# A change to a kernel

A Trainium2 kernel in Tile. Each change is traced through the code before it is run; then its result is given, and at the end why.

## The inputs

From the reference program:

~~~python
D_MODEL = 1024
BATCH = 1
SEQ = 1024
DEPTH = 2
HEAD_DIM = 64
N_HEADS_GDN = D_MODEL // 2 // HEAD_DIM
N_HEADS_RWKV = D_MODEL // 2 // HEAD_DIM
W_GDN = N_HEADS_GDN * HEAD_DIM
W_RWKV = N_HEADS_RWKV * HEAD_DIM
CONV_WIDTH = 4
GDN_CHUNK = 64
RWKV_DECAY_LORA = 64
RWKV_ICLR_LORA = 64
RWKV_GATE_LORA = 128
RWKV_GN_EPS = 64e-5
RWKV_IN = 3 * W_RWKV + RWKV_DECAY_LORA + RWKV_ICLR_LORA + RWKV_GATE_LORA
AB_IN = 4 * W_GDN + 2 * N_HEADS_GDN + RWKV_IN
AB_SPLITS = [3 * W_GDN, 4 * W_GDN, 4 * W_GDN + N_HEADS_GDN, 4 * W_GDN + 2 * N_HEADS_GDN]
RWKV_SPLITS = [W_RWKV, 2 * W_RWKV, 3 * W_RWKV, 3 * W_RWKV + RWKV_DECAY_LORA,
               3 * W_RWKV + RWKV_DECAY_LORA + RWKV_ICLR_LORA]
N_HEADS_RET = 8
RET_KEY_DIM = D_MODEL // N_HEADS_RET
RET_VAL_DIM = 2 * RET_KEY_DIM
W_RET_V = N_HEADS_RET * RET_VAL_DIM
RET_IN = 2 * D_MODEL + 2 * W_RET_V
RET_SPLITS = [D_MODEL, 2 * D_MODEL, 2 * D_MODEL + W_RET_V]
RET_CHUNK = 128
RET_GN_EPS = 1e-6
D_FF = 4 * D_MODEL
~~~

The reference program's inputs, by name, type and shape:

~~~text
x: float32 [1, 1024, 1024]
norm_mix_pre: float32 [2, 1024]
norm_mix_post: float32 [2, 1024]
norm_mlp_pre: float32 [2, 1024]
norm_mlp_post: float32 [2, 1024]
mlp_w_up: float32 [2, 1024, 4096]
mlp_w_down: float32 [2, 4096, 1024]
ab_w_in: float32 [1, 1024, 3856]
gdn_conv_w: float32 [1, 4, 1536]
gdn_a_log: float32 [1, 8]
gdn_dt_bias: float32 [1, 8]
gdn_norm_w: float32 [1, 64]
rwkv_mu: float32 [1, 1792]
rwkv_w0: float32 [1, 512]
rwkv_w2: float32 [1, 64, 512]
rwkv_a0: float32 [1, 512]
rwkv_a2: float32 [1, 64, 512]
rwkv_g2: float32 [1, 128, 512]
rwkv_k_k: float32 [1, 512]
rwkv_k_a: float32 [1, 512]
rwkv_r_k: float32 [1, 8, 64]
rwkv_ln_w: float32 [1, 512]
rwkv_ln_b: float32 [1, 512]
ab_w_out: float32 [1, 1024, 1024]
ret_w_in: float32 [1, 1024, 6144]
ret_gn_w: float32 [1, 2048]
ret_w_out: float32 [1, 2048, 1024]
~~~

## The kernel

This version passes the check below. Parts that the changes do not touch are left out, as marked.

~~~python
import math
from contextlib import ExitStack
from itertools import count
import numpy as np
import concourse.bass as bass
import concourse.tile as tile
from concourse import mybir
from concourse._compat import with_exitstack
F32 = mybir.dt.float32
F32R = mybir.dt.float32r
BF16 = mybir.dt.bfloat16
I32 = mybir.dt.int32
# ... lines 13 to 16 left out
P = 128
D = 1024
T = 1024
KT = D // P
HT = 512
# ... lines 22 to 24 left out
NH_RET = 8
# ... lines 26 to 32 left out
C_SIN = C_COS + T
C_ABV = C_SIN + T
# ... lines 35 to 37 left out
class Region:
    def __init__(self, pool, *spans):
        self.pool, self.open = pool, []
        self.free = [(lo, hi) for a, b in spans for lo, hi in zip(PIECES, PIECES[1:]) if a <= lo and hi <= b]
    def area(self, bufs=1):
        return Area(self, bufs)
    def cut(self, n, dt):
        n = -(-n // 8) * 8
        fits = [o for o in self.open if o[1] == dt and o[0].shape[1] - o[2] >= n]
        if fits:
            o = min(fits, key=lambda o: o[0].shape[1] - o[2])
        else:
            lo, hi = next(f for f in self.free if 256 * (f[1] - f[0]) >= n)
            self.free.remove((lo, hi))
            o = [self.pool.tile([P, 256 * (hi - lo)], dt, tag=f"piece{lo}", name=f"piece{lo}_{next(COUNT)}"), dt, 0]
            self.open.append(o)
        o[2] += n
        return o[0][:, o[2] - n : o[2]]
class Area:
    def __init__(self, region, bufs):
        self.region, self.bufs, self.rings = region, bufs, {}
    def take(self, shape, tag, dt, bufs=None):
        n = int(np.prod(shape[1:]))
        if tag not in self.rings:
            self.rings[tag] = [self.region.cut(n, dt) for _ in range(bufs or self.bufs)]
        ring = self.rings[tag]
        buf = ring.pop(0)
        ring.append(buf)
        v = buf[:, 0:n]
        if len(shape) == 2:
            return v
        names = "abcd"[: len(shape) - 1]
        return v.rearrange(f"p ({' '.join(names)}) -> p {' '.join(names)}", **dict(zip(names, shape[1:])))
class Banks:
    def __init__(self, banks):
        self.banks = list(banks)
    def area(self, bufs):
        return Area(self, bufs)
    def cut(self, n, dt):
        return self.banks.pop(0)
@with_exitstack
def hybrid_block_kernel(
# ... lines 80 to 82 left out
    norms: bass.AP,
    mlp_w_up: bass.AP,
    mlp_w_down: bass.AP,
    ab_w_in: bass.AP,
    ab_w_out: bass.AP,
    ret_w_in: bass.AP,
    ret_w_out: bass.AP,
    vecs: bass.AP,
    gdn_a_log: bass.AP,
    gdn_dt_bias: bass.AP,
    rwkv_w2: bass.AP,
    rwkv_a2: bass.AP,
    rwkv_g2: bass.AP,
    cst: bass.AP,
    out: bass.AP,
):
    nc = tc.nc
    PE, ACT, DVE, POOL, SP = nc.tensor, nc.scalar, nc.vector, nc.gpsimd, nc.sync
    PSUM = bass.MemoryType.PSUM
    uid = [0]
    def mk(pool, shape, tag, dt=F32, **kw):
        if isinstance(pool, Area):
            return pool.take(shape, tag, dt, **kw)
        uid[0] += 1
        return pool.tile(shape, dt, tag=tag, name=f"{tag}_{uid[0]}", **kw)
    glob = ctx.enter_context(tc.tile_pool(name="glob", bufs=1))
    tiny = ctx.enter_context(tc.tile_pool(name="tiny", bufs=4))
    dram = ctx.enter_context(tc.tile_pool(name="dram", bufs=1, space=bass.MemoryType.DRAM))
    sbuf = ctx.enter_context(tc.tile_pool(name="sbuf", bufs=1))
    psum = ctx.enter_context(tc.tile_pool(name="psum", bufs=1, space=PSUM))
    banks = [mk(psum, [P, HT], f"bank{i}") for i in range(8)]
    def region(*spans):
        return Region(sbuf, *spans)
    def bank_area(*ids):
        return Banks([banks[i] for i in ids]).area(len(ids))
    def rows(ap):
        return [ap[t * P : (t + 1) * P, :] for t in range(8)]
    h1, h2, h3 = ([mk(dram, [P, D], f"h{i}_{t}") for t in range(8)] for i in (1, 2, 3))
# ... lines 121 to 126 stand in the diff
    vec = mk(glob, [P, V_N], "vec")
    def value(gen):
        while True:
            try:
                next(gen)
            except StopIteration as e:
                return e.value
    spent = [0.0]
    def mm(ps, lhsT, rhs, start, stop):
        PE.matmul(ps, lhsT, rhs, start=start, stop=stop)
        n = max(256, int(np.prod(rhs.shape[1:])) * (1 if rhs.dtype == F32R else 2))
        spent[0] += n / 2400 * (1 if rhs.dtype == F32R else 2)
    wp = [region((32, 40)).area(2), None]
    def weight_area(a, b):
        wp[1] = region((a, b)).area((b - a) // 8)
    def load_w(src, inner, parts=None, eng=DVE):
        raw = mk(wp[0], [P, D], "wr")
        SP.dma_start(raw.rearrange("p (k c) -> p k c", c=inner), src)
        return split_w(raw, inner, eng, parts)
    def split_w(raw, inner, eng=DVE, parts=None):
        hi = mk(parts or wp[1], [P, D], "wh", F32R)
        lo = mk(parts or wp[1], [P, D], "wl", F32R)
        ACT.copy(hi, raw)
        eng.tensor_tensor(out=lo, in0=raw, in1=hi, op=ALU.subtract)
        return hi.rearrange("p (k c) -> p k c", c=inner), lo.rearrange("p (k c) -> p k c", c=inner)
    def col_tile(w, c0, parts=None, eng=DVE):
        return load_w(w[:, c0 : c0 + P].rearrange("(k p) c -> p k c", p=P), P, parts, eng)
    def proj(ps, w, u):
        wh, wl = w
        for k in range(KT):
            mm(ps, wh[:, k, :], u[0][k], k == 0, False)
            mm(ps, wh[:, k, :], u[1][k], False, False)
            mm(ps, wl[:, k, :], u[0][k], False, k == KT - 1)
    def rsqrt(s, n):
        y = mk(tiny, [P, n], f"rs_y{n}")
        t = mk(tiny, [P, n], f"rs_t{n}")
        DVE.tensor_scalar(out=t.bitcast(I32), in0=s.bitcast(I32), scalar1=1, scalar2=None, op0=ALU.logical_shift_right)
        DVE.tensor_scalar(
            out=y.bitcast(I32), in0=t.bitcast(I32), scalar1=-1.0, scalar2=float(0x5F3759DF), op0=ALU.mult, op1=ALU.add
        )
        for _ in range(3):
            DVE.tensor_tensor(out=t, in0=y, in1=y, op=ALU.mult)
            DVE.scalar_tensor_tensor(out=t, in0=t, scalar=-0.5, in1=s, op0=ALU.mult, op1=ALU.mult)
            DVE.scalar_tensor_tensor(out=y, in0=t, scalar=1.5, in1=y, op0=ALU.add, op1=ALU.mult)
        return y
    def load_row(pool, ap, n, tag, **kw):
        t = mk(pool, [P, n], tag, **kw)
        SP.dma_start(t, ap.partition_broadcast(P))
        return t
    def rms(xt, junk):
        ss = mk(tiny, [P, 1], "ms")
        ACT.activation(junk, xt, AF.Square, accum_out=ss)
        r = mk(tiny, [P, 1], "mr")
        t = mk(tiny, [P, 1], "mt")
        ACT.activation(r, ss, AF.Sqrt, scale=1.0 / D, bias=eps)
        DVE.tensor_scalar(out=ss, in0=ss, scalar1=1.0 / D, scalar2=EPS, op0=ALU.mult, op1=ALU.add)
        DVE.reciprocal(r, r)
        DVE.tensor_tensor(out=t, in0=r, in1=r, op=ALU.mult)
        DVE.scalar_tensor_tensor(out=t, in0=t, scalar=-0.5, in1=ss, op0=ALU.mult, op1=ALU.mult)
        DVE.scalar_tensor_tensor(out=r, in0=t, scalar=1.5, in1=r, op0=ALU.add, op1=ALU.mult)
        return r
    def post_norm(nrm, nu, f, res, dst, t, wb, junk):
        xt = mk(nrm, [P, D], "nx")
        SP.dma_start(xt, res[t])
        u = mk(nu, [P, D], "nu", bufs=1)
        r = rms(f, u) if junk is None else None
        POOL.tensor_tensor(out=u, in0=f, in1=wb, op=ALU.mult)
        r = r or rms(f, junk)
        DVE.scalar_tensor_tensor(out=xt, in0=u, scalar=r, in1=xt, op0=ALU.mult, op1=ALU.add)
        SP.dma_start(dst[t], xt)
        return xt
    def pre_norm(u, xt, wb, psp, sink):
        r = rms(xt, u)
        DVE.scalar_tensor_tensor(out=u, in0=xt, scalar=r, in1=wb, op0=ALU.mult, op1=ALU.mult)
        yield
        for g in range(2):
            ps = mk(psp[0], [P, 4, P], psp[1])
            for j in range(4):
                k = 4 * g + j
                PE.transpose(ps[:, j, :], u[:, k * P : (k + 1) * P], ident)
            sink(g, ps)
    def pair(pool, name):
        return [[mk(pool, [P, 4, HT], f"{name}{n}{g}", F32R) for g in range(2)] for n in "HL"]
    def tiles(u):
        return [[x[k // 4][:, k % 4, :] for k in range(KT)] for x in u]
    def to_pair(u, t):
        tt = slice(t * P, t * P + P)
        def sink(g, ps):
            ACT.copy(u[0][g][:, :, tt], ps)
            DVE.tensor_tensor(out=u[1][g][:, :, tt], in0=ps, in1=u[0][g][:, :, tt], op=ALU.subtract)
        return sink
    def to_dram(stage, tag, t, **kw):
        s = mk(stage, [P, KT, P], tag, **kw)
        def sink(g, ps):
            ACT.copy(s[:, 4 * g : 4 * g + 4, :], ps)
            if g:
                SP.dma_start(ud[t // 4][:, :, t % 4 * P : t % 4 * P + P], s)
        return sink
    def load_u(u, hf):
        for q in range(4):
            raw = mk(wp[0], [P, D], "wr").rearrange("p (k t) -> p k t", k=2)
            SP.dma_start(raw, ud[hf][:, 2 * q : 2 * q + 2, :])
            k = slice(2 * (q % 2), 2 * (q % 2) + 2)
            split_act(u[0][q // 2][:, k, :], u[1][q // 2][:, k, :], raw)
    def split_act(hi, lo, y):
        ACT.copy(hi, y)
        DVE.tensor_tensor(out=lo, in0=y, in1=hi, op=ALU.subtract)
    def bc(ap, n):
        sh = list(ap.shape)
        return ap.unsqueeze(len(sh)).to_broadcast(sh + [n])
    def layer0(meanwhile):
        with ExitStack() as es:
            up = region((0, 32)).area()
# ... lines 240 to 242 left out
            ug = pair(up, "u")
            nrm = region((156, 204)).area(2)
# ... lines 245 to 255 left out
            wb = load_row(nrm, norms[0], D, "wrow", bufs=1)
# ... lines 257 to 266 left out
            def fetch():
                c0 = next(todo, None)
                if c0 is None:
                    return
                raw = mk(wp[0], [P, D], "wr")
                n = 16 if c0 == 2048 else P
                SP.dma_start(
                    raw[:, 0 : KT * n].rearrange("p (k c) -> p k c", c=n),
                    ab_w_in[:, c0 : c0 + n].rearrange("(k p) c -> p k c", p=P),
                )
                ahead.append([c0, raw])
            def ready():
                for a in ahead:
                    if len(a) == 2 and a[0] == 2048:
                        w = mk(wp[1], [P, D], "wh", F32R)[:, 0 : KT * 32].rearrange("p (k c) -> p k c", c=32)
                        raw = a[1][:, 0 : KT * 16].rearrange("p (k c) -> p k c", c=16)
# ... lines 283 to 292 left out
            for t in range(8):
                sink = to_pair(ug, t) if t < 4 else to_dram(nrm, "st", t)
# ... lines 295 to 305 left out
            us = tiles(ug)
# ... lines 307 to 368 left out
            def project(c0, steps):
                a = ahead.pop(0)
                assert a[0] == c0
                wh, wl = a[2]
# ... lines 373 to 385 left out
            def shifted(i, hf, tag, steps, bufs=None):
                ps = yield from project(2064 + P * i, steps)
                xs = mk(fm, [P, HT], tag, bufs=bufs or (4 if tag == "x" else 2))
                mu = vec[:, V_MU + i : V_MU + i + 1]
# ... lines 390 to 426 left out
            def small(hf, r):
# ... lines 428 to 440 left out
                sh = [P, NCH, 8]
# ... lines 442 to 444 left out
                tmp = mk(fm, [P, 5, NCH, 8], "kk", bufs=1)
# ... lines 446 to 486 left out
            def base_inverse(dm, r):
# ... lines 488 to 494 left out
                tmp = mk(pp, [P, 128], "Xt", bufs=1)
# ... lines 496 to 654 left out
            def rwkv_c(p, hf, r):
                par = 0
                S = S_r[p]
# ... lines 658 to 662 left out
                for j in range(NCH):
                    M3 = []
                    for hd in range(2):
                        hr = slice(64 * hd, 64 * hd + 64)
                        sl = slice(j * P, j * P + P)
# ... lines 668 to 675 left out
                    first, final = hf == 0 and j == 0, hf == 1 and j == NCH - 1
# ... lines 677 to 725 left out
                rs = rsqrt(s, 8)
# ... lines 727 to 744 left out
            def gdn_a(p, hf, sm, r):
# ... lines 746 to 802 left out
                def query2():
                    squares(1)
                    rs = rsqrt(ss.rearrange("p a b -> p (a b)"), 16)
# ... lines 806 to 820 left out
                for dst, f in ((MT, kf), (AT, qf)):
                    for hd in range(2):
                        hr = slice(64 * hd, 64 * hd + 64)
                        ps = mk(psb, [P, NCH, P], "ab")
                        for j in range(NCH):
                            sl = slice(j * P, j * P + P)
# ... lines 827 to 839 left out
            def gdn_c(p, hf, r):
                par = 1
                S = S_g[p]
# ... lines 843 to 847 left out
                for j in range(NCH):
                    first, final = hf == 0 and j == 0, hf == 1 and j == NCH - 1
# ... lines 850 to 890 left out
                DVE.tensor_scalar(out=s, in0=s, scalar1=1.0 / 64, scalar2=EPS, op0=ALU.mult, op1=ALU.add)
                rs = rsqrt(s, 8)
                DVE.tensor_tensor(out=rs, in0=rs, in1=cq, op=ALU.mult)
                DVE.tensor_tensor(
                    out=heads(O), in0=heads(O), in1=bc(rs.rearrange("p (j h) -> p j h", h=2), 64), op=ALU.mult
# ... lines 896 to 905 left out
                else:
                    SP.dma_start(yd[hf][p], y)
            sms = [{}, {}]
            last = {}
            def stage_a(kind, p, hf, r):
                if kind == 0 and p == 0:
                    if hf:
                        ug = pair(up, "u")
                        for k in range(KT):
                            raw = mk(fm, [P, HT], "x", bufs=4)
                            SP.dma_start(raw, ud[hf][:, k, :])
                            split_act(ug[0][k // 4][:, k % 4, :], ug[1][k // 4][:, k % 4, :], raw)
                            yield
                        us[:] = tiles(ug)
                    yield from small(hf, sms[hf])
                yield from (gdn_a if kind else rwkv_a)(p, hf, sms[hf], r)
            def stage_b(kind, p, hf, r):
                yield from base_inverse(r["dm"], r)
            def stage_c(kind, p, hf, r):
                yield from (gdn_c if kind else rwkv_c)(p, hf, r)
            def weave(units, stages, waits, keep):
# ... lines 927 to 931 left out
                while live or n < len(units):
                    if free and n < len(units) and n - keep in ended and (n < 2 or "go" in units[n - 2][3]):
                        live.append([now, 0, n, stages[0](*units[n])])
# ... lines 935 to 938 left out
                    _, k, i, gen = t
                    now = max(now, t[0])
                    before = spent[0]
                    wait = next(gen, gen)
                    now += spent[0] - before
                    if wait is not gen:
                        t[0] = now + (waits[k] if wait is None else wait)
# ... lines 946 to 948 left out
                    if k + 1 < len(stages):
                        live.append([max(now, t[0]), k + 1, i, stages[k + 1](*units[i])])
                    else:
                        ended.add(i)
            units = [(kind, p, hf, {}) for hf in range(2) for p in range(4) for kind in range(2)]
            weave(units, (stage_a, stage_b, stage_c), (0.3, 0.5, 3.1), 4)
            order = ((0, 1), (4, 5), (2, 6), (3, 7))
            for hf in range(2):
                yg = pair(up, "u")
                yH, yL = tiles(yg)
                for k in (k for ks in order for k in ks):
                    y = last.get((hf, k))
                    if y is None:
                        y = mk(fm, [P, HT], "x", bufs=4)
                        SP.dma_start(y, yd[hf][k])
                    split_act(yH[k], yL[k], y)
                def weights(ks, c):
                    src = ab_w_out[:, HT * c : HT * c + HT].rearrange("(k p) c -> p k c", p=P)
                    return load_w(src[:, ks[0] : ks[1] + 1 : ks[1] - ks[0]], HT)
                def part(ps, t, ks, w):
                    wh, wl = w
                    tt = slice(t * P, t * P + P)
                    for i, k in enumerate(ks):
                        mm(ps, yH[k][:, tt], wh[:, i, :], k == 0, False)
                        mm(ps, yL[k][:, tt], wh[:, i, :], False, False)
                        mm(ps, yH[k][:, tt], wl[:, i, :], False, k == 7)
                def put(ps, t, c):
                    fs = mk(fm, [P, HT], "x", bufs=4)
                    ACT.copy(fs, ps)
                    SP.dma_start(fd[4 * hf + t][:, HT * c : HT * c + HT], fs)
                for c in range(2):
                    pss = [mk(*((psj, [P, HT], "pj") if t % 2 else (psb, [P, HT], "ab"))) for t in range(4)]
                    if hf and c:
                        weight_area(40, 72)
                        ws = [(ks, weights(ks, c)) for ks in order]
                        meanwhile()
                        for t, ps in enumerate(pss):
                            for ks, w in ws:
                                part(ps, t, ks, w)
                            put(ps, t, c)
                            meanwhile()
                    else:
                        for ks in order:
                            w = weights(ks, c)
                            for t, ps in enumerate(pss):
# ... lines 994 to 1115 stand in the diff
            f = [mk(fp, [P, D], f"rf{t}") for t in range(4)]
            late.extend(f)
            psj, psc, pst = bank_area(4, 5, 6), bank_area(1, 2, 3), bank_area(7, 0)
            us = tiles(ug)
            tabs = {}
            def load_table(c, n, pool=None, off=0):
                tabs[c] = mk(pool or cp, [P, n], f"tab{c}")
                SP.dma_start(tabs[c], cst[:, c + off : c + off + n])
            load_table(C_KD, NH_RET, glob)
            load_table(C_QD, D)
            load_table(C_DEC, D)
            def table(c, i, n):
                return tabs[c][:, i : i + n]
            S = [mk(fp, [P, 256], f"S{h}") for h in range(NH_RET)]
            lg = np.log1p(-np.exp2(-5.0 - np.arange(NH_RET, dtype=np.float32))).astype(np.float32)
            def project(c0):
                w = col_tile(ret_w_in, c0)
                ps = mk(psj, [P, HT], "pj")
                proj(ps, w, us)
                return ps
            def rope(c0, hf, tag):
                ps = project(c0)
                cos, sin = tabs[C_COS], tabs[C_SIN]
                t = mk(tp, [P, HT], "ropet")
                a = mk(tp, [P, HT], tag)
                DVE.tensor_tensor(out=t[0:64], in0=ps[64:128], in1=sin[64:128], op=ALU.mult)
                DVE.tensor_tensor(out=t[64:128], in0=ps[0:64], in1=sin[0:64], op=ALU.mult)
                DVE.tensor_tensor(out=a, in0=ps, in1=cos, op=ALU.mult)
                POOL.tensor_tensor(out=a, in0=a, in1=t, op=ALU.add)
                return a
            def split(pool, shape, tag):
                return mk(pool, shape, tag + "H", F32R), mk(pool, shape, tag + "L", F32R)
            def mm3(ps, a, b, j, start, stop):
                n = j if b[0].shape[1] > 1 else 0
                mm(ps, a[0][:, j, :], b[0][:, n, :], start, False)
                mm(ps, a[1][:, j, :], b[0][:, n, :], False, False)
                mm(ps, a[0][:, j, :], b[1][:, n, :], False, stop)
            def output(h, group, by_token=False):
                def weights(cq):
                    rows_, cols = slice(256 * (h - 1), 256 * (h + 1)), slice(256 * cq, 256 * cq + 256)
                    return load_w(ret_w_out[rows_, cols].rearrange("(k p) c -> p k c", p=P), 256)
                def part(t, cq, w):
                    wh, wl = w
                    tt, cc = slice(t * P, t * P + P), slice(256 * cq, 256 * cq + 256)
                    ps = mk(psj, [P, 256], "pj")
                    for kk in range(4):
                        gH, gL = group[kk // 2]
                        mm(ps, gH[:, kk % 2, tt], wh[:, kk, :], kk == 0, False)
                        mm(ps, gL[:, kk % 2, tt], wh[:, kk, :], False, False)
                        mm(ps, gH[:, kk % 2, tt], wl[:, kk, :], False, kk == 3)
                    if h == 1:
                        ACT.copy(f[t][:, cc], ps)
                    else:
                        DVE.tensor_tensor(out=f[t][:, cc], in0=f[t][:, cc], in1=ps, op=ALU.add)
                if by_token:
                    ws = [weights(cq) for cq in range(4)]
                    for t in range(4):
                        meanwhile()
                        for cq in range(4):
                            part(t, cq, ws[cq])
# ... lines 1176 to 1181 left out
            def normed(nrm, w1, w2, t):
                xt = post_norm(nrm, nrm, f[t], h2, h3, t, w1, None)
                yield
                yield from pre_norm(f[t], xt, w2, (pst, "tr"), to_dram(nrm, "st", t, bufs=2))
            pend, steps = [], []
            def step():
                for gen in steps.pop(0) if steps else ():
                    next(gen, None)
            for hf in range(2):
# ... lines 1191 to 1193 left out
                for h in range(NH_RET):
                    q = rope(P * h, hf, "q")
                    step()
                    while behind:
                        next(behind.pop(0), None)
# ... lines 1199 to 1202 left out
                    while behind:
                        next(behind.pop(), None)
                    qd, t = split(hp, [P, NCH, P], "qd"), mk(tp, [P, NCH, P], "ropet")
                    POOL.tensor_tensor(
# ... lines 1207 to 1209 left out
                    ACT.copy(qd[0], t)
                    POOL.tensor_tensor(out=qd[1], in0=t, in1=qd[0], op=ALU.subtract)
                    pt = mk(pst, [P, NCH, P], "tr")
                    nk = NCH - hf
                    for j in range(nk):
                        PE.transpose(pt[:, j, :], k[:, j * P : (j + 1) * P], ident)
                    kd = split(hp, [P, NCH, P], "kd")
                    ACT.activation(kd[0][:, 0:nk], pt[:, 0:nk], AF.Copy, scale=table(C_KD, h, 1))
                    DVE.scalar_tensor_tensor(
                        out=kd[1][:, 0:nk], in0=pt[:, 0:nk], scalar=table(C_KD, h, 1), in1=kd[0][:, 0:nk],
                        op0=ALU.mult, op1=ALU.subtract,
                    )
                    ws = [load_w(
# ... lines 1223 to 1225 left out
                    for t2 in range(2):
                        ps = mk(psj, [P, 2, 256], "pj")
                        for t1 in range(2):
                            t = 2 * t2 + t1
                            tt = slice(t * P, t * P + P)
                            for kk in range(KT):
                                wh, wl = ws[kk // 4]
# ... lines 1233 to 1245 left out
                    for j in range(NCH):
                        sl = slice(j * P, j * P + P)
# ... lines 1248 to 1255 left out
                    st = mk(tiny, [P, NCH, 2], "st")
                    for j in range(NCH):
                        py = mk(psc, [P, 256], "pc")
                        first, last = hf == 0 and j == 0, hf == 1 and j == NCH - 1
# ... lines 1260 to 1280 left out
                    rs = rsqrt(var, NCH)
# ... lines 1282 to 1310 left out
                if hf == 0:
                    nrm = region((0, 24)).area(1)
                    w1, w2 = (load_row(nrm, norms[4 + i], D, "wrow", bufs=2) for i in (1, 2))
                    run = [normed(nrm, w1, w2, t) for t in range(4)]
                    steps = [[run[i] for i in range(n - 2, n + 1) if 0 <= i < 4] for n in range(6)]
    m = mlp(0, rows(x), h1, h2)
    layer0(lambda: next(m, None))
    ug, behind = value(m)
# ... lines 1319 to 1343 left out
    same = (idx[:, None] // 64) == (idx[None, :] // 64)
# ... lines 1345 to 1364 left out
def _layout(i):
    a = {k: np.asarray(v) for k, v in i.items()}
    norms = np.stack([a[n][layer] for layer in range(2)
# ... lines 1368 to 1370 left out
    parts = [v.reshape(-1, P).T for v in cols]
# ... lines 1372 to 1393 left out
def kernel(**inputs):
# ... lines 1395 to 1399 left out
    for name, a in _layout(inputs).items():
        a = np.ascontiguousarray(a)
        arrays[f"in_{name}_dram"] = a
        args.append(
            nc.dram_tensor(f"in_{name}_dram", a.shape, mybir.dt.from_np(a.dtype), kind="ExternalInput").ap()
        )
    args.append(nc.dram_tensor("out_0_dram", (T, D), F32, kind="ExternalOutput").ap())
# ... lines 1407 to 1410 left out
~~~

## The check

Each version is built for the chip and then run in the instruction-level simulator with its race detector on. The run must end, and the outputs must be finite and agree with the reference within bounds. A version can fail by a data race, a semaphore race, a deadlock, NaN or inf, wrong values, a read of memory that it has not written, or a refusal by the build. The simulator fills memory that was never written with NaN and refuses most reads of bytes that still belong to an earlier tile. Tile gives a tile its slot at its first write; tiles of one tag take their slots in the order in which the code first writes them, while other ready work may be reordered; a deadlock over slots is found when the kernel is built.

## Change 1, to the kernel above

~~~diff
--- before.py
+++ after.py
@@ -121,6 +121,7 @@
     fd = [mk(dram, [P, D], f"fd{t}") for t in range(8)]
     ud = [mk(dram, [P, KT, HT], f"ud{i}") for i in range(2)]
     yd = [[mk(dram, [P, HT], f"yd{hf}{k}") for k in range(KT)] for hf in range(2)]
+    hds = [{(f, t): mk(dram, [P, 4, HT], f"hd{c}{f}{t}") for f in range(2) for t in range(2)} for c in range(4)]
     ident = mk(glob, [P, P], "ident")
     eps = mk(glob, [P, 1], "eps")
     POOL.memset(eps, EPS)
@@ -994,122 +995,298 @@
                                 part(ps, t, ks, w)
                         for t, ps in enumerate(pss):
                             put(ps, t, c)
+    def split_in(area, shape, src, tag, eng=DVE):
+        hi, lo = mk(area, shape, tag + "H", F32R), mk(area, shape, tag + "L", F32R)
+        ACT.copy(hi, src)
+        eng.tensor_tensor(out=lo, in0=src, in1=hi, op=ALU.subtract)
+        return hi, lo
+    def post_norm_in(nrm, f, res, dst, t, wb, junk):
+        xt = mk(nrm, [P, D], "nx")
+        SP.dma_start(xt, res[t])
+        r = rms(f, junk)
+        POOL.tensor_tensor(out=f, in0=f, in1=wb, op=ALU.mult)
+        DVE.scalar_tensor_tensor(out=xt, in0=f, scalar=r, in1=xt, op0=ALU.mult, op1=ALU.add)
+        SP.dma_start(dst[t], xt)
+        return xt
     def mlp(layer, res, mid, dst, late=()):
         if True:
-            hp = region((0, 32)).area(4)
+            b11, b21 = ([mk(region((a, a + 16)).area(), [P, 4, HT], f"b{n}{i}", F32R) for i in "HL"]
+                        for a, n in ((140, 11), (156, 21)))
             if layer:
-                up = [region((140, 172)).area(), region((104, 136)).area()]
-                nrm, nrm2 = region((40, 64)).area(2), region((88, 104)).area(3)
-                begin = region((64, 72)).area()
+                wrow, nrm, tmp = region((24, 32)).area(2), region((32, 40)).area(2), region((172, 180)).area()
+                nfa = None
+                at = dict(t1=104, t2=120, t3=40, b22=56, t4=88)
+                ring, keep = region((180, 204)).area(6), region((16, 24)).area(2)
+                late_r = region((72, 80)).area(4)
             else:
-                up = [region((140, 172)).area(), region((172, 196), (128, 136)).area()]
-                nrm, nrm2 = region((104, 128)).area(2), region((72, 88)).area(3)
-                begin = region((88, 96)).area()
-            fp, tp = region((72, 104)).area(), region((136, 140)).area(2)
-            psu, psd, pst = bank_area(4, 5, 6, 0), bank_area(1, 2, 3), bank_area(7, 0)
+                wrow, nrm, tmp = region((32, 40)).area(2), region((180, 188)).area(2), region((24, 32)).area()
+                nfa = region((172, 180)).area(2)
+                at = dict(t1=104, t2=120, t3=188, b22=72, t4=88)
+                ring, keep = region((40, 72)).area(8), region((16, 24)).area(2)
+                late_r = region((172, 180)).area(4)
+            raws = region((0, 16)).area(2)
+            tp = region((136, 140)).area(1)
             psx = bank_area(7, 6, 5, 4)
-            ug = [pair(up[i], f"mu{i}") for i in range(2)]
-            us = [tiles(u) for u in ug]
-            wrow = nrm if layer else region((196, 204)).area(2)
+            psn = bank_area(3, 2)
+            ug = [[b11[i], b21[i]] for i in range(2)]
+            ops = {"b11": b11, "b21": b21}
+            if layer:
+                load_u(ug, 0)
             w1 = load_row(wrow, norms[4 * layer + 1], D, "wrow")
             w2 = load_row(wrow, norms[4 * layer + 2], D, "wrow")
+            def combine(t):
+                tt = slice(t % 4 * P, t % 4 * P + P)
+                sh = [P, 4, P]
+                if "t1" not in ops:
+                    for n, a in at.items():
+                        ops[n] = [mk(region((a, a + 16)).area(), [P, 4, HT], f"{n}{i}", F32R) for i in "HL"]
+                ts = {}
+                def put(n, src, eng):
+                    hi, lo = (x[:, :, tt] for x in ops[n])
+                    ACT.copy(hi, src)
+                    eng.tensor_tensor(out=lo, in0=src, in1=hi, op=ALU.subtract)
+                def sink(g, ps):
+                    if g == 0:
+                        ts["b12"] = mk(tp, sh, "b12")
+                        ts["t1"] = mk(tmp, sh, "t1")
+                        ACT.copy(ts["b12"], ps)
+                        DVE.tensor_tensor(out=ts["t1"], in0=ps, in1=b11[0][:, :, tt], op=ALU.subtract)
+                        DVE.tensor_tensor(out=ts["t1"], in0=ts["t1"], in1=b11[1][:, :, tt], op=ALU.subtract)
+                        put("t1", ts["t1"], DVE)
+                        return
+                    for n in ("t2", "t3", "t4"):
+                        ts[n] = mk(tmp, sh, n)
+                    DVE.tensor_tensor(out=ts["t2"], in0=ps, in1=ts["t1"], op=ALU.subtract)
+                    DVE.tensor_tensor(out=ts["t3"], in0=ps, in1=ts["b12"], op=ALU.subtract)
+                    put("b22", ps, DVE)
+                    put("t2", ts["t2"], DVE)
+                    POOL.tensor_tensor(out=ts["t4"], in0=b21[0][:, :, tt], in1=ts["t2"], op=ALU.subtract)
+                    put("t3", ts["t3"], POOL)
+                    POOL.tensor_tensor(out=ts["t4"], in0=ts["t4"], in1=b21[1][:, :, tt], op=ALU.add)
+                    put("t4", ts["t4"], POOL)
+                return sink
             def normed(t):
                 if layer:
                     f = late[t - 4]
                 else:
-                    f = mk(nrm, [P, D], "nf")
+                    f = mk(nfa, [P, D], "nf")
                     SP.dma_start(f, fd[t])
-                junk = mk(tp, [P, HT], "relu").bitcast(BF16)
-                xt = post_norm(nrm, nrm2 if layer else nrm, f, res, mid, t, w1, junk)
-                yield
-                yield from pre_norm(
-                    mk(nrm2, [P, D], "nv"), xt, w2, (psx if t < 4 else psd, "pd"), to_pair(ug[t // 4], t % 4)
-                )
-            first = {0: col_tile(mlp_w_up[layer], 0, begin, POOL)}
+                junk = mk(tp, [P, HT], "junk").bitcast(BF16)
+                xt = post_norm_in(nrm, f, res, mid, t, w1, junk)
+                yield
+                yield from pre_norm(f, xt, w2, (psx if t < 4 else psn, "pd"),
+                                    to_pair(ug, t) if t < 4 else combine(t))
             run = [normed(t) for t in range(8)]
             if layer:
-                load_u(ug[0], 0)
-                steps = ((), (4,), (5, 4), (6, 5, 4), (7, 6, 5))
+                steps = ((), (4,), (5, 4), (6, 5), (7, 6))
             else:
-                steps = ((0, 1, 0, 2, 1, 3, 2), (0, 3), (1,), (2,), (3,))
+                steps = ((0, 1, 0, 2, 1, 3, 2), (0, 3), (1,), (2, 4), (3, 5, 4))
             for ts in steps:
                 for t in ts:
                     next(run[t], None)
                 yield
+            def quads(p):
+                raw = mk(raws, [P, KT, 2 * P], "raw")
+                SP.dma_start(raw, mlp_w_up[layer][:, 2 * P * p : 2 * P * (p + 1)].rearrange("(k p) c -> p k c", p=P))
+                return {f"a{f + 1}{k + 1}": raw[:, 4 * k : 4 * k + 4, P * f : P * f + P] for f in range(2) for k in range(2)}
+            def operand(src, eng=DVE):
+                return split_in(ring, [P, 4, P], src, "op", eng)
+            def product(ps, w, u, start, stop):
+                for k in range(4):
+                    PE.matmul(ps, w[0][:, k, :], u[0][:, k, :], start=start and k == 0, stop=False, skip_group_check=True)
+                    PE.matmul(ps, w[0][:, k, :], u[1][:, k, :], start=False, stop=False, skip_group_check=True)
+                    PE.matmul(ps, w[1][:, k, :], u[0][:, k, :], start=False, stop=stop and k == 3, skip_group_check=True)
+            psu = bank_area(0, 1, 4, 5, 6, 7, 2, 3)
+            hd = hds
+            def store(p, f, t, r):
+                POOL.tensor_tensor(out=r, in0=r, in1=r, op=ALU.mult)
+                SP.dma_start(hd[p // 4][f, t][:, p % 4, :], r)
+            def first_part(p, q, w11, w12, rs):
+                b1 = mk(psu, [P, HT], "pu")
+                product(b1, w11, b11, True, False)
+                x1 = mk(keep, [P, HT], "x1")
+                ACT.copy(x1, b1)
+                return b1, x1
+            def second_part(p, b1, w12, rs):
+                product(b1, w12, b21, False, True)
+                r = mk(rs, [P, HT], "r")
+                ACT.activation(r, b1, AF.Relu)
+                store(p, 0, 0, r)
+            begun = []
+            for p in range(2):
+                q = quads(p)
+                begun.append((q, operand(q["a11"]), operand(q["a12"])))
             if layer == 0:
-                weight_area(40, 72)
-            def upward(*tiles, between=()):
-                between = iter(between)
-                ws = [first.pop(i, None) or col_tile(mlp_w_up[layer], P * i, None, POOL if i < 4 else DVE) for i in tiles]
-                hs = [(mk(hp, [P, T], "hH", F32R), mk(hp, [P, T], "hL", F32R)) for i in tiles]
-                for hf in range(2):
-                    sl = slice(HT * hf, HT * hf + HT)
-                    for w, (hH, hL) in zip(ws, hs):
-                        ps = mk(psu, [P, HT], "pu")
-                        proj(ps, w, us[hf])
-                        r = mk(tp, [P, HT], "relu")
-                        ACT.activation(r, ps, AF.Relu)
-                        ACT.activation(hH[:, sl], r, AF.Square)
-                        DVE.tensor_tensor(out=r, in0=r, in1=r, op=ALU.mult)
-                        DVE.tensor_tensor(out=hL[:, sl], in0=r, in1=hH[:, sl], op=ALU.subtract)
-                        for t in next(between, ()):
-                            next(run[t], None)
-                return hs
-            def downward(i0, hs, after=None):
-                ws = [load_w(mlp_w_down[layer, P * (i0 + n) : P * (i0 + n + 1), :].rearrange("p (k c) -> p k c", k=2), 512)
-                      for n in range(len(hs))]
-                for t in range(8):
-                    tt = slice(t * P, t * P + P)
-                    for c in range(2):
-                        ps = mk(psd, [P, HT], "pd")
-                        for n, ((hH, hL), (wh, wl)) in enumerate(zip(hs, ws)):
-                            mm(ps, hH[:, tt], wh[:, c, :], n == 0, False)
-                            mm(ps, hL[:, tt], wh[:, c, :], False, False)
-                            mm(ps, hH[:, tt], wl[:, c, :], False, n == len(hs) - 1)
-                        dstf = facc[t][:, HT * c : HT * c + HT]
-                        if i0 == 0:
-                            ACT.copy(dstf, ps)
+                for t in (6, 5, 4, 7, 6, 5, 7, 6, 7, 7):
+                    next(run[t], None)
+            else:
+                for t in (7, 6, 5, 4, 7, 6, 5, 7, 6, 7):
+                    next(run[t], None)
+            parts = [first_part(p, begun[p][0], begun[p][1], begun[p][2], keep) for p in range(2)]
+            for p in range(2):
+                second_part(p, parts[p][0], begun[p][2], keep)
+            sums = region((24, 32)).area()
+            us_ = region((32, 40)).area(2)
+            for p in range(16):
+                if p < 2:
+                    q = begun[p][0]
+                    b1, x1 = parts[p]
+                else:
+                    q = quads(p)
+                    b1, x1 = first_part(p, q, operand(q["a11"]), None, late_r)
+                S = mk(sums, [P, 4, 4, P], "S")
+                POOL.tensor_tensor(out=S[:, 0], in0=q["a21"], in1=q["a22"], op=ALU.add)
+                POOL.tensor_tensor(out=S[:, 1], in0=S[:, 0], in1=q["a11"], op=ALU.subtract)
+                POOL.tensor_tensor(out=S[:, 2], in0=q["a11"], in1=q["a21"], op=ALU.subtract)
+                POOL.tensor_tensor(out=S[:, 3], in0=q["a12"], in1=S[:, 1], op=ALU.subtract)
+                b6 = mk(psu, [P, HT], "pu")
+                product(b6, operand(S[:, 1]), ops["t2"], True, True)
+                u2 = mk(us_, [P, HT], "u2")
+                DVE.tensor_tensor(out=u2, in0=x1, in1=b6, op=ALU.add)
+                b7 = mk(psu, [P, HT], "pu")
+                product(b7, operand(S[:, 2]), ops["t3"], True, False)
+                u3 = mk(us_, [P, HT], "u3")
+                DVE.tensor_tensor(out=u3, in0=u2, in1=b7, op=ALU.add)
+                b5 = mk(psu, [P, HT], "pu")
+                product(b5, operand(S[:, 0]), ops["t1"], True, False)
+                r22 = mk(late_r, [P, HT], "r")
+                DVE.tensor_tensor(out=r22, in0=u3, in1=b5, op=ALU.add)
+                ACT.activation(r22, r22, AF.Relu)
+                store(p, 1, 1, r22)
+                if p >= 2:
+                    second_part(p, b1, operand(q["a12"]), late_r)
+                product(b7, operand(q["a22"]), ops["t4"], False, True)
+                r21 = mk(late_r, [P, HT], "r")
+                DVE.tensor_tensor(out=r21, in0=u2, in1=b7, op=ALU.add)
+                ACT.activation(r21, r21, AF.Relu)
+                store(p, 1, 0, r21)
+                product(b5, operand(S[:, 3]), ops["b22"], False, True)
+                r12 = mk(late_r, [P, HT], "r")
+                DVE.tensor_tensor(out=r12, in0=u2, in1=b5, op=ALU.add)
+                ACT.activation(r12, r12, AF.Relu)
+                store(p, 0, 1, r12)
+            place = dict(a11=0, a21=8, b22=140, b12=148, a12=188, b11=196, a22=172, b21=180)
+            raw = {n: mk(region((a, a + 8)).area(), [P, 4, HT], n) for n, a in place.items()}
+            def fetch(c, *names):
+                for n in names:
+                    i, j = int(n[1]) - 1, int(n[2]) - 1
+                    for s in range(2):
+                        if n[0] == "a":
+                            src = hd[c][j, i][:, 2 * s : 2 * s + 2, :]
                         else:
-                            DVE.tensor_tensor(out=dstf, in0=dstf, in1=ps, op=ALU.add)
-                    if after is not None:
-                        after(t)
-            if layer == 0:
-                for t in (4, 5, 4):
-                    next(run[t])
-                steps = ((6, 5, 4), (7, 6, 5), (7, 6), (7,))
-            else:
-                steps = ((7, 6), (7,))
-            hs = upward(0, 1, 2, 3, between=steps)
+                            r0 = 2 * P * (4 * c + 2 * s)
+                            src = mlp_w_down[layer][r0 : r0 + 4 * P, HT * j : HT * j + HT].rearrange(
+                                "(q f p) d -> f p q d", f=2, p=P)[i]
+                        SP.dma_start(raw[n][:, 2 * s : 2 * s + 2, :], src)
+            fetch(0, "a11", "a21", "b22", "b12", "b11", "a22", "a12", "b21")
+            half = region((24, 32)).area(1)
+            ring = region((104, 136), (40, 56)).area(3)
+            fp = region((72, 104)).area()
             facc = [mk(fp, [P, D], f"fa{t}") for t in range(8)]
-            downward(0, hs[:2])
-            prev = (2, hs[2:])
-            for g in range(2, 15):
-                hs = upward(2 * g) + upward(2 * g + 1)
-                downward(*prev)
-                prev = (2 * g, hs)
-            prev[1].extend(upward(30) + upward(31))
-            ug = pair(region((140, 172)).area(), "u") if layer == 0 else None
-            nrm = region((40, 72) if layer else (104, 136)).area(2)
-            w1 = load_row(nrm, norms[4 * layer + 3], D, "wrow")
-            if layer == 0:
-                w2 = load_row(nrm, norms[4], D, "wrow")
-            def finish(t):
-                junk = mk(tp, [P, HT], "relu").bitcast(BF16)
-                xt = post_norm(nrm, nrm, facc[t], mid, dst, t, w1, junk)
-                yield
-                if layer == 0:
-                    sink = to_pair(ug, t) if t < 4 else to_dram(nrm, "st", t, bufs=1)
-                    yield from pre_norm(mk(nrm, [P, D], "nv"), xt, w2, (pst, "tr"), sink)
-            run = [finish(t) for t in range(8)]
-            def after(t):
+            single = {n: mk(region((a, a + 8)).area(), [P, 4, HT], f"acc{n}") for n, a in ((7, 16), (6, 56), (1, 64))}
+            acc = {
+                **{n: [x[:, t, :] for t in range(4)] for n, x in single.items()},
+                2: [facc[t][:, 0:HT] for t in range(4)], 3: [facc[t][:, HT:D] for t in range(4)],
+                4: [facc[t + 4][:, 0:HT] for t in range(4)], 5: [facc[t + 4][:, HT:D] for t in range(4)],
+            }
+            psd = bank_area(0, 1, 2, 3, 4, 5, 6, 7)
+            sh = [P, 2, HT]
+            def plus(eng, out, a, b, op=ALU.add):
+                eng.tensor_tensor(out=out, in0=a, in1=b, op=op)
+            def prepare(n, s, v):
+                v = {k: x[:, 2 * s : 2 * s + 2, :] for k, x in raw.items()}
+                if n == 7:
+                    a, b = mk(half, sh, "s3"), mk(half, sh, "t3")
+                    plus(POOL, a, v["a11"], v["a21"], ALU.subtract)
+                    plus(POOL, b, v["b22"], v["b12"], ALU.subtract)
+                elif n == 5:
+                    a, b = v["a21"], v["b12"]
+                    plus(POOL, a, a, v["a22"])
+                    plus(POOL, b, b, v["b11"], ALU.subtract)
+                elif n == 6:
+                    a, b = v["a21"], v["b12"]
+                    plus(POOL, a, a, v["a11"], ALU.subtract)
+                    plus(POOL, b, v["b22"], b, ALU.subtract)
+                elif n == 3:
+                    a, b = v["a12"], v["b22"]
+                    plus(POOL, a, a, v["a21"], ALU.subtract)
+                elif n == 4:
+                    a, b = v["a22"], v["b12"]
+                    plus(POOL, b, b, v["b21"], ALU.subtract)
+                else:
+                    a, b = (v["a11"], v["b11"]) if n == 1 else (v["a12"], v["b21"])
+                return split_in(ring, sh, a, "a"), split_in(ring, sh, b, "b")
+            def flush(n, c, t, ps):
+                a = acc[n][t]
+                if c == 0:
+                    ACT.copy(a, ps)
+                elif c == 3 and n == 4:
+                    plus(DVE, a, a, ps, ALU.subtract)
+                else:
+                    plus(DVE, a, a, ps)
+            def combined(n):
+                for t in range(4):
+                    v = {k: x[t] for k, x in acc.items()}
+                    if n == 7:
+                        plus(POOL, v[4], v[7], v[4], ALU.subtract)
+                    elif n == 1:
+                        plus(POOL, v[2], v[2], v[1])
+                    elif n == 5:
+                        plus(POOL, v[3], v[3], v[5])
+                        plus(POOL, v[5], v[5], v[7])
+                    elif n == 6:
+                        plus(DVE, v[1], v[1], v[6])
+                        plus(DVE, v[3], v[3], v[1])
+                        plus(DVE, v[4], v[4], v[1])
+                        plus(POOL, v[5], v[5], v[1])
+            frees = {5: ("b11",), 6: ("a11",), 3: ("a21", "b22", "a12"), 4: ("b12", "a22", "b21")}
+            order = (7, 1, 5, 6, 2, 3, 4)
+            run = []
+            def end(t):
                 for i in range(t, max(t - 3, -1), -1):
                     next(run[i], None)
-            downward(*prev, after)
-            return ug, [run[i] for i in (7, 6, 7)]
+            for c in range(4):
+                for n in order:
+                    pss = [mk(psd, [P, HT], "pd") for _ in range(4)]
+                    lastn = c == 3 and n in (3, 4)
+                    if c == 3 and n == 3:
+                        ugn = pair(region((140, 172)).area(), "u") if layer == 0 else None
+                        nrm, rowa = region((0, 8)).area(2), region((8, 16)).area(2)
+                        stp, jk = region((16, 24)).area(2), region((136, 140)).area(1)
+                        w1 = load_row(rowa, norms[4 * layer + 3], D, "wrow")
+                        if layer == 0:
+                            w2 = load_row(rowa, norms[4], D, "wrow")
+                        pst = bank_area(0, 1, 2, 3)
+                        def finish(t):
+                            junk = mk(jk, [P, HT], "junk").bitcast(BF16)
+                            xt = post_norm_in(nrm, facc[t], mid, dst, t, w1, junk)
+                            yield
+                            if layer == 0:
+                                sink = to_pair(ugn, t) if t < 4 else to_dram(stp, "st", t, bufs=2)
+                                yield from pre_norm(facc[t], xt, w2, (pst, "tr"), sink)
+                        run.extend(finish(t) for t in range(8))
+                    for s in range(2):
+                        a, b = prepare(n, s, raw)
+                        if s and n in frees and c < 3:
+                            fetch(c + 1, *frees[n])
+                        for t in range(4):
+                            tt = slice(t * P, t * P + P)
+                            for q in range(2):
+                                PE.matmul(pss[t], a[0][:, q, tt], b[0][:, q, :], start=s == 0 and q == 0, stop=False)
+                                PE.matmul(pss[t], a[1][:, q, tt], b[0][:, q, :], start=False, stop=False)
+                                PE.matmul(pss[t], a[0][:, q, tt], b[1][:, q, :], start=False, stop=s == 1 and q == 1)
+                            if s:
+                                flush(n, c, t, pss[t])
+                                if lastn:
+                                    end(t + (4 if n == 4 else 0))
+                    if c == 3:
+                        combined(n)
+            return ugn, [run[i] for i in (7, 6, 7)]
     def layer1(ug, behind, late, meanwhile):
         if True:
             rest, early = region((72, 136)), region((40, 72))
             yp, Yp, sp = region((0, 24)).area(3), region((24, 32)).area(2), region((136, 140)).area(1)
+            wp[0] = region((32, 40)).area(2)
             weight_area(172, 204)
             cp, tp = early.area(1), early.area(2)
             fp, hp = rest.area(1), rest.area(2)
~~~

### Trace

1. Hunks in order. Hunk 1 adds 16 DRAM tiles `hd{c}{f}{t}` of [P, 4, HT].
 - Hunk 2 adds `split_in` and `post_norm_in`; the latter scales `f` in place instead of using a separate `nu` tile.
 - It then rewrites `mlp`: new regions, `combine` (operands t1 to t4 and b22), a seven-product up projection over `psu` (banks 0,1,4,5,6,7,2,3), storage in `hd`, a seven-product down projection over `psd` (8 banks), and new finishing generators.
 - Hunk 3 (in `layer1`) resets `wp[0]` to a fresh region (32, 40).

2. Space. One unit is 1 KiB (256 fp32). `raws`: two [P, 8, 256] of 8 KiB fill 0 to 16. `keep`: x1 and r, two each of 2 KiB, 8 KiB. `ring` in layer 0: 8 × 2 KiB × (H and L) = 32 KiB in 40 to 72; in layer 1, 6 × 2 × 2 = 24 KiB in 180 to 204. `tmp`: four 2 KiB tiles. `tp`: b12 plus junk, 4 KiB. Down `ring`: 4 tags × 3 × 4 KiB = 48 KiB in 32 + 16. Everything fits if PIECES cuts at multiples of 8 there; PIECES itself is left out.

3. Is the up algebra right? S0 = a21+a22, S1 = S0−a11, S2 = a11−a21, S3 = a12−S1. t1 = b12−b11, t2 = b22−t1, t3 = b22−b12, t4 = b21−t2. With u2 = a11·b11 + S1·t2, the code gives r22 = u2 + S2·t3 + S0·t1. It gives r21 = u2 + S2·t3 + a22·t4, where t4's reversed sign supplies the needed minus. It gives r12 = u2 + S0·t1 + S3·b22. These are the Winograd forms, and b1 becomes a11·b11 + a12·b21.

4. Open PSUM groups. p=0 and p=1 take banks 0 and 1 for b1; the loop then takes 4,5,6 for p=0 and 7,2,3 for p=1; p=2 takes 0,1,4,5. A group reopened within one p (b7, b5 or b1) is at most a few takes old, and the ring has eight. Each bank carries one group, so `start` clears no other partial sum. A synchronised mid-group read such as `ACT.copy(x1, b1)` is allowed by the Trainium skill's PSUM page. This closes.

5. Down algebra. n=7 uses a11−a21 and b22−b12; n=5 forms a21+a22 and b12−b11 in place; n=6 subtracts a11 and forms b22 minus that; n=3 uses a12 minus the n=6 operand; n=4 subtracts b21. `combined(7)` sets v4 = v7 − v4, and `flush` subtracts the final n=4 product. Four quadrants come out right.

6. Are there slot cycles at c=3, n=3? `w1 = load_row(rowa, ...)` first-writes piece 8 before `prepare(3)` reads `a21`, which lives there. `ugn`'s second H tile takes piece 148 while `prepare(4)` still reads `b12`. In both cases the older tile's readers do not depend on the new write: `prepare(3)` needs no `w1`, and `prepare(4)` with its matmuls in banks 4 to 7 needs no sink. Ready work may be reordered, so the older readers can go first and release the slot. No cycle is shown, though these are risky.

7. Layer-0 token pipeline: how many nexts does a token need? `normed`: next 1 runs `f = mk(nfa, [P, D], "nf")`, the load of `fd[t]` and `post_norm_in`. Next 2 runs `rms(xt, u)` and writes u. Next 3 runs the transposes of `u` and the sink. The call is now `pre_norm(f, xt, w2, ...)`, so u is f itself and the nf buffer must live from next 1 through next 3. Previously u was a separate `nv` tile from `nrm2`, an area of 3.

8. How many nf buffers exist? `nfa = region((172, 180)).area(2)` with 4 KiB each: exactly two, call them A and B. `Area.take` rotates with `ring.pop(0)` and `ring.append(buf)`; the two are slices of one pool tile, so reuse has no slot wait that would preserve contents. Overlap tracking orders only the accesses in program order.

9. Run the first step `(0, 1, 0, 2, 1, 3, 2)`:
 - 0#1: f0 = A. 1#1: f1 = B. 0#2: u0 written to A.
 - 2#1: f2 = A, and `SP.dma_start(f, fd[t])` overwrites u0, which has not been transposed.
 - 1#2: u1 written to B. 3#1: f3 = B, overwriting u1.
 - 2#2: u2 written to A.

 Next step `(0, 3)`: 0#3 transposes A, which now holds u2, into token tile 0's columns of b11 and b21. Then 3#2 writes u3 to B. Step `(1,)`: 1#3 transposes B, which holds u3. Tiles 2 and 3 are transposed correctly in their turn. So token tiles 0 and 1 receive the activations of tiles 2 and 3.

10. Could a hidden ordering save it? 0#3 comes after 2#1 in the code, and both name the same bytes, so the tracked dependence makes the transpose read the later data. The second half repeats it: `(2, 4)` and `(3, 5, 4)` put f4 in A, f5 in B and u4 in A; then the list `(6, 5, 4, ...)` runs 6#1 into A before 4#3. Tile 4's transposes read tile 6's scaled f instead.

11. Does layer 1 share this? There f is `late[t - 4]`, one buffer per token, and the `nx` ring of 2 goes 4, 5, 4#2, 6, 5#2, 7, so each xt is consumed before reuse. It is clean. The finishing generators use `facc[t]`, also one per token.

12. Layer-0 placement: `nfa` and `nrm` in 172 to 188 are first written while `layer0`'s last `put` calls still use `fm`, whose region is left out. If it lay there, the new tiles would wait for its slot, but a slot cycle would follow only if those `put` calls depended on the new tiles' work; nothing printed shows it. `tmp` in piece 24 is written only after the last `part` reads yL, since 4#3 comes after the final `meanwhile`.

13. Weighing. The certain fault on every schedule is the two-deep `nf` ring holding data that needs longer life: finite but wrong MLP inputs for several 128-token tiles in layer 0. All bytes are written and ordered, so neither race nor NaN is expected. A slot deadlock in steps 6 or 12 is possible but unsupported by the printed lines. The forecast is wrong values.

Verdict before the run: it gives wrong values (chance of passing: 4 in 100).

### Result

The version deadlocked.

~~~text
DeadlockException: Deadlock detected!
Tile piece180_75_10110 (needed by I-10125, InstDMACopy from kernel.py::1180) is waiting for a slot of tag 'piece180' of pool 'sbuf' (bufs=1); all of that tag's slots are held by piece180_45_7684.
Tile piece40_88_10143 (needed by I-10207, InstTensorCopy from kernel.py::1000) is waiting for a slot of tag 'piece40' of pool 'sbuf' (bufs=1); all of that tag's slots are held by piece40_58_7995.
Tile piece140_38_7674 (needed by I-7808, InstTensorTensor from kernel.py::217) is waiting for a slot of tag 'piece140' of pool 'sbuf' (bufs=1); all of that tag's slots are held by piece140_37_7673.
Tile piece156_40_7676 (needed by I-7814, InstTensorTensor from kernel.py::217) is waiting for a slot of tag 'piece156' of pool 'sbuf' (bufs=1); all of that tag's slots are held by piece156_39_7675.
If the tiles on a line above must be live at the same time, raise bufs= for their tag or give some of them another tag.
  line 1584, in kernel: with _tile.TileContext(nc, schedule_with_timeline_sim=True) as tc:
~~~

## Trying a fix

The message has token 0's low-half subtractions (line 217) waiting: piece140_38 for piece140_37, piece156_40 for piece156_39. In the new `b11, b21` lines, `region((a, a + 16)).area()` stands inside the `for i in "HL"` loop, so each half gets a fresh region and cuts its first piece, under a tag with one slot. The high half holds it until the products, which need the low half. The waits at lines 1180 and 1000 are later code queued behind. The `ops[n]` line repeats the slip for t1 to t4 and b22. A repair must share one area per pair; more bufs would cost space. Step 9's overwrite of `nf` holds and lies behind this fault: token t may load only after token t-2's transposes, so reordering `steps` needs no space.

~~~diff
--- before.py
+++ after.py
@@ -1011,6 +1011,6 @@
     def mlp(layer, res, mid, dst, late=()):
         if True:
-            b11, b21 = ([mk(region((a, a + 16)).area(), [P, 4, HT], f"b{n}{i}", F32R) for i in "HL"]
-                        for a, n in ((140, 11), (156, 21)))
+            b11, b21 = ([mk(ar, [P, 4, HT], f"b{n}{i}", F32R) for i in "HL"]
+                        for ar, n in ((region((140, 156)).area(), 11), (region((156, 172)).area(), 21)))
             if layer:
                 wrow, nrm, tmp = region((24, 32)).area(2), region((32, 40)).area(2), region((172, 180)).area()
@@ -1040,5 +1040,6 @@
                 if "t1" not in ops:
                     for n, a in at.items():
-                        ops[n] = [mk(region((a, a + 16)).area(), [P, 4, HT], f"{n}{i}", F32R) for i in "HL"]
+                        ar = region((a, a + 16)).area()
+                        ops[n] = [mk(ar, [P, 4, HT], f"{n}{i}", F32R) for i in "HL"]
                 ts = {}
                 def put(n, src, eng):
@@ -1081,5 +1082,5 @@
                 steps = ((), (4,), (5, 4), (6, 5), (7, 6))
             else:
-                steps = ((0, 1, 0, 2, 1, 3, 2), (0, 3), (1,), (2, 4), (3, 5, 4))
+                steps = ((0, 1, 0, 1), (0, 2, 2), (1, 3, 3), (2, 4), (3, 5, 4))
             for ts in steps:
                 for t in ts:
@@ -1118,5 +1119,5 @@
                 begun.append((q, operand(q["a11"]), operand(q["a12"])))
             if layer == 0:
-                for t in (6, 5, 4, 7, 6, 5, 7, 6, 7, 7):
+                for t in (4, 6, 5, 5, 7, 6, 6, 7, 7):
                     next(run[t], None)
             else:
~~~

Each pair now spends its full 16 units: two tiles of 8, in separate pieces or side by side in one. Every layer 0 token still gets three calls, and each `nf` buffer is transposed before its next load. The second pieces, such as 112 and 196, are newly occupied, but their later tiles come after the products. The remaining risks are the left-out `PIECES` boundaries, a slot cycle around `ugn`, and accuracy of the seven-product form. A pass is more likely than not. Chance of passing: 71 in 100.

The patched version passed the check.

The run confirms that the patched version, not run on a chip, builds and agrees with the reference. One area per pair cures the deadlock; the new call order removes step 9's overwrite. No run tested either part alone, so the need for the reorder rests on the code. Layer 0 no longer starts tokens 2 and 3 in its first step. The try's "must share one area per pair" is stricter than the code asks: `Region` keeps the record of cuts, so two areas over one shared `Region` would do as well. The forecast's "112" guesses at the left-out `PIECES`; its "196" follows from `b11=196` in `place`, whose span of 8 units must be one piece to hold its tile.

## Why change 1 failed

The deciding rule comes from `Region.__init__` and `cut`: a fresh `Region` starts with every piece of its span free and knows nothing of earlier cuts. One area for both halves makes the second cut look past the first. Before the change `pair(up[i], ...)` took both halves from one area, which protected them.

On a chip. The build stops while the instructions are being ordered, so no program exists and nothing reaches a chip.

The trace in hindsight. Step 2 went wrong. It wrote "Everything fits if PIECES cuts at multiples of 8 there", but left `b11`, `b21` and the operands in `at` out of its count. It did not trace `mk`, `region`, `Region.__init__` and `cut` for the comprehension. Those lines are printed, and two fresh regions over one span give one tag whatever `PIECES` holds.

Step 13 then weighed only the slot deadlocks of steps 6 and 12 and took the `nf` ring as "the certain fault on every schedule". The printed lines show a slot deadlock elsewhere, which leaves no schedule. Steps 6 and 12 looked for cycles only between phases, not between two halves of one operand. Step 1 also names a hunk 3, but the diff has two hunks; the `wp[0]` line stands at the end of the second.

The `nf` reuse in steps 8 to 10 recounts correctly, but the build stopped first, so its wrong values were not run. In the patched version each third `next` precedes the reuse of its buffer: 0#3 comes before 2#1, and 4#3 before 6#1.

To carry over. When a change builds an allocator inside a comprehension or loop, work out the tag that each tile gets, since a fresh `Region` over the same span hands out the same first piece to a request of the same size. Two tiles of one `bufs=1` tag that one instruction reads and writes cannot both get a slot.
